# Rescheduling of the memory-row loads and of the x transposes within the memory key/value projection loop

A Trainium2 kernel in Tile, reviewed for correctness before it was run.

## The reference

~~~python
import jax, jax.numpy as jnp
from jax import lax
import numpy as np
D_MODEL = 1024
BATCH = 1
SEQ = 512
DEPTH = 1
N_HEADS_A = 8
N_KV_HEADS_A = 2
HEAD_DIM_A = 64
IDX_HEADS = 8
IDX_DIM = 64
TOPK_MAX = 256
Q_BLOCK = 128
CONV_CH = 512
CONV_WIDTH = 31
N_MEM = 256
MEM_HEADS = 4
MEM_HEAD_DIM = 128
N_BRANCHES = 3
N_GROUPS = 4
EXPERTS_PER_GROUP = 8
N_EXPERTS = N_GROUPS * EXPERTS_PER_GROUP
TOP_K_INNER = 2
D_FF_EXPERT = 256
ROPE_THETA = 10000.0
EPS = 1e-6
SPLIT_SIZES = (
    N_HEADS_A * HEAD_DIM_A,
    N_KV_HEADS_A * HEAD_DIM_A,
    N_KV_HEADS_A * HEAD_DIM_A,
    IDX_HEADS * IDX_DIM,
    IDX_DIM,
    IDX_HEADS,
    2 * CONV_CH,
    MEM_HEADS * MEM_HEAD_DIM,
    N_BRANCHES * D_MODEL,
)
IN_COLS = sum(SPLIT_SIZES)
kernel_name = "hybrid_dsa_conformer_memory_hiermoe"
def rmsnorm(x, g):
    xf = x.astype(jnp.float32)
    y = xf * lax.rsqrt(jnp.mean(xf * xf, axis=-1, keepdims=True) + EPS)
    return (y * g.astype(jnp.float32)).astype(x.dtype)
def layernorm(x, g, b):
    xf = x.astype(jnp.float32)
    mu = jnp.mean(xf, axis=-1, keepdims=True)
    var = jnp.mean(jnp.square(xf - mu), axis=-1, keepdims=True)
    y = (xf - mu) * lax.rsqrt(var + EPS)
    return (y * g.astype(jnp.float32) + b.astype(jnp.float32)).astype(x.dtype)
def rope(x, pos):
    d = x.shape[-1]
    half = d // 2
    inv = ROPE_THETA ** (-jnp.arange(half, dtype=jnp.float32) / half)
    ang = pos.astype(jnp.float32)[:, None] * inv[None, :]
    cos = jnp.cos(ang)[None, :, None, :]
    sin = jnp.sin(ang)[None, :, None, :]
    xf = x.astype(jnp.float32)
    x1, x2 = xf[..., :half], xf[..., half:]
    out = jnp.concatenate([x1 * cos - x2 * sin, x2 * cos + x1 * sin], axis=-1)
    return out.astype(x.dtype)
def dsa_attention(q, k, v, q_idx, k_idx, w_idx, topk):
    B, S = q.shape[0], q.shape[1]
    G = N_HEADS_A // N_KV_HEADS_A
    n_blocks = S // Q_BLOCK
    key_pos = jnp.arange(S)
    w_idx = w_idx.astype(jnp.float32) * (IDX_HEADS ** -0.5)
    scale = HEAD_DIM_A ** -0.5
    def block(i):
        start = i * Q_BLOCK
        qb = lax.dynamic_slice_in_dim(q, start, Q_BLOCK, axis=1)
        qib = lax.dynamic_slice_in_dim(q_idx, start, Q_BLOCK, axis=1)
        wib = lax.dynamic_slice_in_dim(w_idx, start, Q_BLOCK, axis=1)
        tpos = start + jnp.arange(Q_BLOCK)
        logits = jnp.einsum('bqhd,bsd->bqhs', qib, k_idx,
                            preferred_element_type=jnp.float32) * (IDX_DIM ** -0.5)
        score = jnp.einsum('bqh,bqhs->bqs', wib, jax.nn.relu(logits))
        causal = key_pos[None, :] <= tpos[:, None]
        score = jnp.where(causal[None], score, -jnp.inf)
        _, sel = lax.top_k(score, topk)
        valid = sel <= tpos[None, :, None]
        kg = jax.vmap(lambda kk, ii: kk[ii])(k, sel)
        vg = jax.vmap(lambda vv, ii: vv[ii])(v, sel)
        qg = qb.reshape(B, Q_BLOCK, N_KV_HEADS_A, G, HEAD_DIM_A)
        s = jnp.einsum('bqhgd,bqkhd->bqhgk', qg, kg,
                       preferred_element_type=jnp.float32) * scale
        s = jnp.where(valid[:, :, None, None, :], s, -jnp.inf)
        p = jax.nn.softmax(s, axis=-1)
        o = jnp.einsum('bqhgk,bqkhd->bqhgd', p.astype(vg.dtype), vg)
        return o.reshape(B, Q_BLOCK, N_HEADS_A * HEAD_DIM_A)
    out = lax.map(block, jnp.arange(n_blocks))
    return jnp.moveaxis(out, 0, 1).reshape(B, S, N_HEADS_A * HEAD_DIM_A)
def conformer_conv(conv_in, conv_w, conv_b, ln_g, ln_b):
    a, gte = jnp.split(conv_in, 2, axis=-1)
    u = a * jax.nn.sigmoid(gte)
    y = lax.conv_general_dilated(
        u, conv_w, window_strides=(1,), padding=[(CONV_WIDTH - 1, 0)],
        dimension_numbers=('NWC', 'WIO', 'NWC'), feature_group_count=CONV_CH)
    y = y + conv_b
    return jax.nn.silu(layernorm(y, ln_g, ln_b))
def memory_attention(q_m, mem, g_mem, w_mem_kv, g_qm, g_km):
    B, S = q_m.shape[0], q_m.shape[1]
    M = mem.shape[1]
    kv = jnp.einsum('bmd,dc->bmc', rmsnorm(mem, g_mem), w_mem_kv)
    k_m, v_m = jnp.split(kv, 2, axis=-1)
    k_m = rmsnorm(k_m.reshape(B, M, MEM_HEADS, MEM_HEAD_DIM), g_km)
    v_m = v_m.reshape(B, M, MEM_HEADS, MEM_HEAD_DIM)
    q = rmsnorm(q_m.reshape(B, S, MEM_HEADS, MEM_HEAD_DIM), g_qm)
    s = jnp.einsum('bshd,bmhd->bhsm', q, k_m,
                   preferred_element_type=jnp.float32) * (MEM_HEAD_DIM ** -0.5)
    p = jax.nn.softmax(s, axis=-1)
    o = jnp.einsum('bhsm,bmhd->bshd', p.astype(v_m.dtype), v_m)
    return o.reshape(B, S, MEM_HEADS * MEM_HEAD_DIM)
def hier_moe(h, w_rg, b_rg, w_re, b_re, w_up, w_down):
    T = h.shape[0]
    g_logits = (h @ w_rg + b_rg).astype(jnp.float32)
    p_g = jax.nn.softmax(g_logits, axis=-1)
    g_sel = jnp.argmax(g_logits, axis=-1)
    p_sel = jnp.take_along_axis(p_g, g_sel[:, None], axis=1)
    e_logits = (h @ w_re + b_re).astype(jnp.float32).reshape(T, N_GROUPS, EXPERTS_PER_GROUP)
    e_in = jnp.take_along_axis(e_logits, g_sel[:, None, None], axis=1)[:, 0]
    top_v, top_i = lax.top_k(e_in, TOP_K_INNER)
    w2 = jax.nn.softmax(top_v, axis=-1) * p_sel
    expert_id = g_sel[:, None] * EXPERTS_PER_GROUP + top_i
    combine = jnp.sum(jax.nn.one_hot(expert_id, N_EXPERTS, dtype=jnp.float32)
                      * w2[..., None], axis=1).astype(h.dtype)
    out = jnp.zeros_like(h)
    for n in range(N_EXPERTS):
        a, b = jnp.split(h @ w_up[n], 2, axis=-1)
        out = out + combine[:, n:n + 1] * ((jax.nn.silu(a) * b) @ w_down[n])
    return out
def setup_inputs(seed: int = 0) -> dict:
    key = jax.random.key(seed)
    ks = jax.random.split(key, 28)
    f32 = jnp.float32
    L = DEPTH
    def nrm(k, shape, fan_in):
        return jax.random.normal(k, shape, f32) * (fan_in ** -0.5)
    def gain(k, shape):
        return 1.0 + 0.05 * jax.random.normal(k, shape, f32)
    def small(k, shape, s):
        return s * jax.random.normal(k, shape, f32)
    return {
        "x": jax.random.normal(ks[0], (BATCH, SEQ, D_MODEL), f32),
        "mem": jax.random.normal(ks[1], (BATCH, N_MEM, D_MODEL), f32),
        "g_mix": gain(ks[2], (L, D_MODEL)),
        "w_in": nrm(ks[3], (L, D_MODEL, IN_COLS), D_MODEL),
        "b_gate": small(ks[4], (L, N_BRANCHES * D_MODEL), 0.02),
        "g_qa": gain(ks[5], (L, HEAD_DIM_A)),
        "g_ka": gain(ks[6], (L, HEAD_DIM_A)),
        "g_idx_k": gain(ks[7], (L, IDX_DIM)),
        "conv_w": nrm(ks[8], (L, CONV_WIDTH, 1, CONV_CH), CONV_WIDTH),
        "conv_b": small(ks[9], (L, CONV_CH), 0.02),
        "ln_g": gain(ks[10], (L, CONV_CH)),
        "ln_b": small(ks[11], (L, CONV_CH), 0.02),
        "g_mem": gain(ks[12], (L, D_MODEL)),
        "w_mem_kv": nrm(ks[13], (L, D_MODEL, 2 * MEM_HEADS * MEM_HEAD_DIM), D_MODEL),
        "g_qm": gain(ks[14], (L, MEM_HEAD_DIM)),
        "g_km": gain(ks[15], (L, MEM_HEAD_DIM)),
        "w_br_a": nrm(ks[16], (L, N_HEADS_A * HEAD_DIM_A, D_MODEL), N_HEADS_A * HEAD_DIM_A),
        "w_br_b": nrm(ks[17], (L, CONV_CH, D_MODEL), CONV_CH),
        "w_br_m": nrm(ks[18], (L, MEM_HEADS * MEM_HEAD_DIM, D_MODEL), MEM_HEADS * MEM_HEAD_DIM),
        "w_o": nrm(ks[19], (L, D_MODEL, D_MODEL), D_MODEL),
        "g_ffn": gain(ks[20], (L, D_MODEL)),
        "w_rg": nrm(ks[21], (L, D_MODEL, N_GROUPS), D_MODEL),
        "b_rg": small(ks[22], (L, N_GROUPS), 0.01),
        "w_re": nrm(ks[23], (L, D_MODEL, N_EXPERTS), D_MODEL),
        "b_re": small(ks[24], (L, N_EXPERTS), 0.01),
        "w_up": nrm(ks[25], (L, N_EXPERTS, D_MODEL, 2 * D_FF_EXPERT), D_MODEL),
        "w_down": nrm(ks[26], (L, N_EXPERTS, D_FF_EXPERT, D_MODEL), D_FF_EXPERT),
    }
def reference(x, mem, g_mix, w_in, b_gate, g_qa, g_ka, g_idx_k, conv_w, conv_b, ln_g, ln_b,
              g_mem, w_mem_kv, g_qm, g_km, w_br_a, w_br_b, w_br_m, w_o, g_ffn,
              w_rg, b_rg, w_re, b_re, w_up, w_down):
    B, S, D = x.shape
    topk = min(TOPK_MAX, S // 4)
    pos = jnp.arange(S, dtype=jnp.int32)
    split_points = []
    acc = 0
    for sz in SPLIT_SIZES[:-1]:
        acc += sz
        split_points.append(acc)
    for l in range(DEPTH):
        h = rmsnorm(x, g_mix[l])
        proj = jnp.einsum('bsd,dc->bsc', h, w_in[l])
        q_a, k_a, v_a, q_i, k_i, w_i, conv_in, q_m, gate_logits = jnp.split(
            proj, split_points, axis=-1)
        q_a = rope(rmsnorm(q_a.reshape(B, S, N_HEADS_A, HEAD_DIM_A), g_qa[l]), pos)
        k_a = rope(rmsnorm(k_a.reshape(B, S, N_KV_HEADS_A, HEAD_DIM_A), g_ka[l]), pos)
        v_a = v_a.reshape(B, S, N_KV_HEADS_A, HEAD_DIM_A)
        q_i = rope(q_i.reshape(B, S, IDX_HEADS, IDX_DIM), pos)
        k_i = rope(rmsnorm(k_i, g_idx_k[l])[:, :, None, :], pos)[:, :, 0, :]
        o_a = dsa_attention(q_a, k_a, v_a, q_i, k_i, w_i, topk)
        o_b = conformer_conv(conv_in, conv_w[l], conv_b[l], ln_g[l], ln_b[l])
        o_m = memory_attention(q_m, mem, g_mem[l], w_mem_kv[l], g_qm[l], g_km[l])
        gates = jax.nn.sigmoid((gate_logits + b_gate[l]).astype(jnp.float32)).astype(x.dtype)
        gates = gates.reshape(B, S, N_BRANCHES, D)
        merged = (gates[:, :, 0] * (o_a @ w_br_a[l])
                  + gates[:, :, 1] * (o_b @ w_br_b[l])
                  + gates[:, :, 2] * (o_m @ w_br_m[l]))
        x = x + merged @ w_o[l]
        h2 = rmsnorm(x, g_ffn[l]).reshape(B * S, D)
        moe = hier_moe(h2, w_rg[l], b_rg[l], w_re[l], b_re[l], w_up[l], w_down[l])
        x = x + moe.reshape(B, S, D)
    return x
_drawn_inputs = setup_inputs
def setup_inputs(seed=0):
    import zlib
    import numpy as np
    out = dict(_drawn_inputs(seed))
    spreads = {}
    factors = {'b_gate': 6.985,
     'g_qa': 3.334,
     'g_ka': 4.107,
     'ln_b': 11.698,
     'g_mem': 3.831,
     'g_qm': 5.763,
     'g_km': 5.743,
     'b_rg': 10.811,
     'b_re': 14.3,
     'conv_b': 6.149,
     'ln_g': 4.329,
     'g_ffn': 3.533}
    for name, (base, spread) in spreads.items():
        noise = np.random.default_rng([zlib.crc32(name.encode()), seed]).standard_normal(out[name].shape)
        drawn = base * np.exp(spread * noise) if base else spread * noise
        out[name] = __import__('jax').numpy.asarray(drawn.astype(out[name].dtype))
    for name, factor in factors.items():
        out[name] = (out[name] * factor).astype(out[name].dtype)
    return out
~~~

## The kernel before

This version passed the check below.

Parts that the change does not touch are left out, as marked.

~~~python
from contextlib import ExitStack
import numpy as np
import concourse.bass as bass
import concourse.tile as tile
from concourse import mybir
F32 = mybir.dt.float32
F32R = mybir.dt.float32r
F16 = mybir.dt.float16
BF16 = mybir.dt.bfloat16
I32 = mybir.dt.int32
U32 = mybir.dt.uint32
AF = mybir.ActivationFunctionType
ALU = mybir.AluOpType
AX = mybir.AxisListType
PSUM = bass.MemoryType.PSUM
DRAM = bass.MemoryType.DRAM
P = 128
D = 1024
S = 512
NT = S // P
KD = D // P
NH = 8
HD = 64
CC = 512
CW = 31
NM = 256
MH = 4
NG = 4
EPG = 8
NE = 32
FF = 256
NW = NE // 2
CAP = 64
EPS = 1e-6
BIG = 1.0e30
GONE = -3.0e38
NPRE = 4
JX = 9
def pair(j):
    e = (j // EPG) * 2 * EPG + j % EPG
    return e, e + EPG
TURN = list(range(NPRE, NW)) + list(range(NPRE))
TURN.insert(TURN.index(JX) + 2, NW)
EARLY = [e for j in TURN[:NPRE] for e in pair(j)]
ENGS = (mybir.EngineType.Pool, mybir.EngineType.Activation, mybir.EngineType.PE,
        mybir.EngineType.DVE, mybir.EngineType.SP)
C_OFF = {}
_n = 0
for _name, _w in (("ones", P), ("iota", P), ("iota32", NE), ("far", 1), ("rows", 6), ("pri", NG), ("tok", NT), ("tie", NE), ("grp", NE), ("late", NE),
                  ("ident", P), ("tri", P), ("diag", P), ("cos", NT * 32), ("sin", NT * 32)):
    C_OFF[_name] = (_n, _n + _w)
    _n += _w
C_KEEP = C_OFF["ident"][0]
C_COLS = _n
S_OFF = {}
_n = 0
for _name, _w in (("g_mix", KD), ("g_mem", KD), ("b_gate", 24), ("conv_b", 4), ("ln_g", 4), ("ln_b", 4),
                  ("g_qm", 1), ("g_km", 1), ("conv_w", 4 * CW), ("g_qa", HD), ("g_k", 3 * HD),
                  ("g_ffn", KD), ("b_r", 36), ("w_r", KD * 36), ("pad", 1)):
    S_OFF[_name] = (_n, _n + _w)
    _n += _w
S_COLS = _n
W_KEYS = ([(n, c) for c in range(4) for n in ("cg", "ca", "qm")] + [(n, k) for n in ("kv", "wo") for k in range(KD)]
          + [("pj", b, c) for b in range(3) for c in range(4)] + [("gt", b, c) for b in range(3) for c in range(8)]
          + [("rkv", i) for i in range(3)] + [(n, i) for n in ("rqi", "rqa") for i in range(4)])
RING = 3
SPLIT = 3
NFREE = 3
POOLED = 23
SLOTS = (["wn"] * NFREE + ["w3"] * 6 + ["w1"] * 6 + ["wx"] * 3 + ["ot"] * 4 + ["mg"] * 4
         + ["w"] * RING + ["wh", "wl", "xc", "wh", "wl", "wh", "wl"]
         + ["hw"] * 3 + ["hx"] * 2 + ["xc", "wg", "s5", "s5"])
AHEAD = 10
CONV_LOW = 1500
TOPK_LOW = 900
def build(nc, tc, I, O, dbg=None):
    V, A, G, T, SY = nc.vector, nc.scalar, nc.gpsimd, nc.tensor, nc.sync
    es = ExitStack()
    with es:
        cpool = es.enter_context(tc.tile_pool(name="cpool", bufs=1))
        wpool = es.enter_context(tc.tile_pool(name="wpool", bufs=RING))
        spool = es.enter_context(tc.tile_pool(name="spool", bufs=SPLIT))
        mpool = es.enter_context(tc.tile_pool(name="mpool", bufs=1))
        dpool = es.enter_context(tc.tile_pool(name="dpool", bufs=1, space=DRAM))
        h2d = dpool.tile([S, D], F32, name="h2d")
        def mark(label):
            if dbg and hasattr(dbg, "mark"):
                dbg.mark(label)
        xt0 = [mpool.tile([P, D], F32, name=f"x{t}", tag="mg", bufs=4) for t in range(NT)]
        p1a, p1b, pps = ExitStack(), ExitStack(), ExitStack()
        hp = es.enter_context(tc.tile_pool(name="hp", bufs=1, side="right"))
        bp = p1b.enter_context(tc.tile_pool(name="bp", bufs=1, side="right"))
        gp = p1a.enter_context(tc.tile_pool(name="gp", bufs=1))
        cst = cpool.tile([P, C_KEEP], F32, name="cst")
        csg = gp.tile([P, C_COLS - C_KEEP], F32, name="csg")
        sm = gp.tile([P, S_COLS], F32, name="sm")
        A.dma_start(sm[:, 0:2 * KD], I["sm"][:, 0:2 * KD])
        C = {k: cst[:, a:b] if b <= C_KEEP else csg[:, a - C_KEEP:b - C_KEEP] for k, (a, b) in C_OFF.items()}
        Q = {k: sm[:, a:b] for k, (a, b) in S_OFF.items()}
        ident = C["ident"]
        identr = cpool.tile([P, P], F32R, name="identr")
        tri16 = cpool.tile([P, 2 * P], BF16, name="tri16")
        nhalf = cpool.tile([P, 16], F32, name="nhalf")
        G.memset(nhalf, -0.5)
        def small(name, n, dt=F32, tag="small", bufs=16):
            return cpool.tile([P, n], dt, name=name, tag=tag, bufs=bufs)
        def split_into(wh, wl, w):
            A.copy(wh, w)
            V.tensor_sub(wl, w, wh.bitcast(F32))
        def raw_w(*key):
            w = wpool.tile([P, 1024], F32, name="w", tag="w")
            SY.dma_start(w, I["wp"][W_KEYS.index(key)])
            return w
        def split_w(w, n=1024):
            wh = spool.tile([P, 1024], F32R, name="wh", tag="wh")
            wl = spool.tile([P, 1024], F32R, name="wl", tag="wl")
            split_into(wh[:, :n], wl[:, :n], w[:, :n])
            return wh, wl
        def next_w(*key, n=1024):
            return split_w(raw_w(*key), n)
        def rsqrt(out, src, mul, add):
            V.tensor_scalar(out, src, mul, add, op0=ALU.mult, op1=ALU.add)
            G.tensor_tensor(out, out, nhalf[:, :out.shape[1]], op=ALU.pow)
        def evac_split(hi, lo, ps, scale=None):
            if scale is None:
                A.copy(hi, ps)
                V.tensor_sub(lo, ps, hi.bitcast(F32))
            else:
                A.activation(hi, ps, AF.Copy, scale=scale)
                V.scalar_tensor_tensor(lo, ps, scale, hi.bitcast(F32), op0=ALU.mult, op1=ALU.subtract)
        def mm3(ps, ah, al, bh, bl, first, last):
            T.matmul(ps, ah, bh, start=first, stop=False)
            T.matmul(ps, ah, bl, start=False, stop=False)
            T.matmul(ps, al, bh, start=False, stop=last)
        pp = pps.enter_context(tc.tile_pool(name="pp", bufs=1, space=PSUM))
        def mmt(name="mm"):
            return pp.tile([P, 512], F32, name=name, tag="mm", bufs=3)
        def pvt(name="pv"):
            return pp.tile([P, 512], F32, name=name, tag="pv", bufs=1)
        def sct(name="sc"):
            return pp.tile([P, 512], F32, name=name, tag="sc", bufs=2)
        def trt(dt=F32):
            return pp.tile([P, 512], dt, name="tr", tag="tr", bufs=2)
        BUFS = dict(A=8, B=8, gt=8, y=4, pt=5, ph=2, pl=2, ms=4)
        def g2(tag, name, dt=F32, shape=(P, 512)):
            pool = bp if tag in ("A", "B") else gp
            return pool.tile(list(shape), dt, name=name, tag=tag, bufs=BUFS[tag])
        def h_pairs(name):
            hi, lo = [], []
            for k in range(KD):
                if k >= 3:
                    x2 = hp.tile([P, 1024], F32R, name=f"{name}{k}", tag="hw" if k < 6 else "hx", bufs=3 if k < 6 else 2)
                    hi.append(x2[:, 0:512])
                    lo.append(x2[:, 512:1024])
                    continue
                tags = ("xh", "xl") if k < 2 else ("th", "ah")
                hi.append(hp.tile([P, 512], F32R, name=f"{name}h{k}", tag=tags[0], bufs=2 if k < 2 else 1))
                lo.append(hp.tile([P, 512], F32R, name=f"{name}l{k}", tag=tags[1], bufs=2 if k < 2 else 1))
            return hi, lo
        def ot_pair(name):
            return [[hp.tile([P, 2, S], F32R, name=f"{name}{v}{i}", tag="ot", bufs=4) for i in range(2)] for v in "hl"]
        conv_w = gp.tile([P, 4 * CW], F32, name="conv_wh")
        bgate = cpool.tile([P, 24], F32, name="bgate")
        lng = gp.tile([P, 8], F32, name="lng")
        gqk = gp.tile([P, 1], F32, name="gqk")
        b_r = cpool.tile([P, 36], F32, name="b_r")
        gwr = cpool.tile([P, KD * 36], F32, name="gwr")
        def rope_tables(g, name):
            t = gp.tile([P, NT, 4, 32], F32, name=name)
            cos = C["cos"].rearrange("p (t d) -> p t d", t=NT)
            sin = C["sin"].rearrange("p (t d) -> p t d", t=NT)
            g1 = g[:, None, 0:32].to_broadcast([P, NT, 32])
            g2_ = g[:, None, 32:64].to_broadcast([P, NT, 32])
            V.tensor_mul(t[:, :, 0, :], cos, g1)
            V.tensor_mul(t[:, :, 1, :], sin, g2_)
            V.tensor_mul(t[:, :, 2, :], cos, g2_)
            V.tensor_mul(t[:, :, 3, :], sin, g1)
            return t
        def sum_sq(ss, xt, on_act, tag="ms"):
            junk = g2(tag, "junk", BF16, (P, D))
            if on_act:
                A.activation(junk, xt, AF.Square, accum_out=ss)
            else:
                V.tensor_tensor_reduce(junk, xt, xt, scale=1.0, scalar=0.0, op0=ALU.mult, op1=ALU.add, accum_out=ss)
        mark("mem kv")
        kv_raw = [raw_w("kv", 0)]
        mx = [hp.tile([P, D], F32, name=f"m{i}", tag=("hx", "hw")[i // 2], bufs=2 + i // 2) for i in range(4)]
        SY.dma_start(mx[0], I["memt"][0])
        kv_raw.append(raw_w("kv", 1))
        SY.dma_start(mx[1], I["memt"][1])
        SY.dma_start(csg[:, 0:P], I["cst"][:, C_KEEP:C_KEEP + P])
        kv_raw.append(raw_w("kv", 2))
        mh = [g2("A", f"mh{k}", F32R) for k in range(4)]
        ml = [g2("A", f"ml{k}", F32R) for k in range(4)]
        for k in range(KD):
            o = (k % 2) * 256
            evac_split(mh[k // 2][:, o:o + 256], ml[k // 2][:, o:o + 256],
                       mx[k // 4][:, (k % 4) * 256:(k % 4 + 1) * 256], Q["g_mem"][:, k:k + 1])
        hh, hl = h_pairs("h")
        def transpose_x():
            for k in range(KD):
                ps = (trt if k % 2 == 0 else sct)()
                for t in range(NT):
                    T.transpose(ps[:, t * P:(t + 1) * P], xn[2 * t + k // 4][:, (k % 4) * P:(k % 4 + 1) * P], ident)
                evac_split(hh[k], hl[k], ps, Q["g_mix"][:, k:k + 1])
        kvp = [[mmt("kv00"), mmt("kv01")], [mmt("kv10"), pvt("kv11")]]
        xn, rm = [], []
        for k in range(KD):
            if k < NT:
                SY.dma_start(xt0[k], I["x"][k])
            elif k < NT + 2:
                SY.dma_start(mx[k - 2], I["mem"][k - NT])
            if k == 3:
                for t in range(NT):
                    ss = small("ss", 1)
                    sum_sq(ss, xt0[t], t != 1, "y")
                    rsqrt(ss, ss, 1.0 / D, EPS)
                    for i in range(2):
                        xn.append(g2("B", f"xn{t}{i}"))
                        V.tensor_scalar_mul(xn[-1], xt0[t][:, i * 512:(i + 1) * 512], ss)
            if k == 5:
                transpose_x()
            wh, wl = split_w(kv_raw[k] if k < RING else raw_w("kv", k))
            for m in range(2):
                o = (k % 2) * 256 + m * P
                ah, al = mh[k // 2][:, o:o + P], ml[k // 2][:, o:o + P]
                for n in range(2):
                    mm3(kvp[m][n], ah, al, wh[:, n * 512:(n + 1) * 512], wl[:, n * 512:(n + 1) * 512],
                        k == 0, k == KD - 1)
        SY.dma_start(sm[:, 2 * KD:], I["sm"][:, 2 * KD:])
        V.tensor_mul(gqk, Q["g_qm"], Q["g_km"])
        for m in range(2):
            rm.append(small("rm", 1, tag="rm", bufs=2))
            sum_sq(rm[m], mx[2 + m], True)
            rsqrt(rm[m], rm[m], 1.0 / D, EPS)
        vmh, vml, kn = [], [], []
        for m in range(2):
            kn.append(g2("ms", f"kn{m}"))
            vmh.append(g2("A", f"vmh{m}", F32R))
            vml.append(g2("A", f"vml{m}", F32R))
            sq = g2("ms", "ksq")
            A.activation(sq, kvp[m][0], AF.Square, scale=rm[m])
            evac_split(vmh[m], vml[m], kvp[m][1], rm[m])
            ss = small("kss", 4)
            V.reduce_sum(ss, sq.rearrange("p (h d) -> p h d", h=MH), axis=AX.X)
            rsqrt(ss, ss, 1.0 / P, EPS)
            V.tensor_scalar_mul(ss, ss, rm[m])
            V.tensor_mul(kn[m].rearrange("p (h d) -> p h d", h=MH), kvp[m][0].rearrange("p (h d) -> p h d", h=MH),
                         ss[:, :, None].to_broadcast([P, MH, P]))
        kmh = [g2("A", f"kmh{i}", F32R) for i in range(2)]
        kml = [g2("A", f"kml{i}", F32R) for i in range(2)]
        for i in range(2):
            ps = trt()
            for h in range(2):
                for m in range(2):
                    T.transpose(ps[:, (2 * h + m) * P:(2 * h + m + 1) * P],
                                kn[m][:, (2 * i + h) * P:(2 * i + h + 1) * P], ident)
            evac_split(kmh[i], kml[i], ps, gqk)
        A.copy(identr, ident)
        ident = identr.bitcast(F32)
        def cm_unit(ps, wh, wl, rh=None, rl=None, parts=1):
            rh, rl = rh or hh, rl or hl
            n = len(rh)
            for i in range(parts):
                for a, b in ((wh, rh), (wl, rh), (wh, rl)):
                    for k in range(i * n // parts, (i + 1) * n // parts):
                        T.matmul(ps, a[:, k * P:(k + 1) * P], b[k], start=(a is wh and b is rh and k == 0),
                                 stop=(b is rl and k == n - 1))
        mark("conv")
        U = [gp.tile([P, CW - 1 + S], F32, name=f"u{c}", tag="u", bufs=4) for c in range(4)]
        Y = [None] * 4
        def conv_tap(c, j):
            w = conv_w[:, c * CW + j:c * CW + j + 1]
            if j == 0:
                Y[c] = g2("y", f"y{c}")
                V.tensor_scalar(Y[c], U[c][:, 0:S], w, Q["conv_b"][:, c:c + 1], op0=ALU.mult, op1=ALU.add)
            else:
                V.scalar_tensor_tensor(Y[c], U[c][:, j:j + S], w, Y[c], op0=ALU.mult, op1=ALU.add)
        for c in range(4):
            ps = mmt()
            cm_unit(ps, *next_w("cg", c))
            if c == 0:
                V.tensor_scalar_mul(conv_w, Q["conv_w"], 0.5)
            th = g2("gt", "th")
            A.activation(th, ps, AF.Tanh, scale=0.5)
            ps = mmt()
            cm_unit(ps, *next_w("ca", c))
            G.memset(U[c][:, 0:CW - 1], 0.0)
            V.scalar_tensor_tensor(U[c][:, CW - 1:], th, 1.0, ps, op0=ALU.add, op1=ALU.mult)
            if c % 2 == 1:
                with tc.high_priority(offset=-CONV_LOW):
                    for j in range(CW):
                        conv_tap(c - 1, j)
                        conv_tap(c, j)
        SY.dma_start(cst, I["cst"][:, 0:C_KEEP])
        SY.dma_start(csg[:, P:], I["cst"][:, C_KEEP + P:])
        V.tensor_copy(tri16[:, 0:P], C["tri"])
        V.tensor_copy(tri16[:, P:2 * P], C["ones"])
        V.tensor_copy(b_r, Q["b_r"])
        V.tensor_scalar_mul(bgate, Q["b_gate"], 0.5)
        V.tensor_scalar_mul(lng[:, 0:4], Q["ln_g"], 0.5)
        V.tensor_scalar_mul(lng[:, 4:8], Q["ln_b"], 0.5)
        V.tensor_mul(gwr.rearrange("p (k e) -> p k e", k=KD), Q["w_r"].rearrange("p (k e) -> p k e", k=KD),
                     Q["g_ffn"][:, :, None].to_broadcast([P, KD, 36]))
        mark("mem attn")
        QM, PM = {}, {}
        def qm_unit(h):
            ps = mmt()
            cm_unit(ps, *next_w("qm", h))
            qh, ql = g2("B", f"qmh{h}", F32R), g2("B", f"qml{h}", F32R)
            sq = g2("ms", "qsq")
            A.activation(sq, ps, AF.Square)
            evac_split(qh, ql, ps)
            ssq = sct("ssq")
            for t in range(NT):
                T.matmul(ssq[:, t:t + 1], sq[:, t * P:(t + 1) * P], C["ones"][:, 0:1], start=True, stop=True)
            rs = small("rsm", NT, tag="rsm", bufs=2)
            rsqrt(rs, ssq[:, 0:NT], 1.0, P * EPS)
            QM[h] = qh, ql, rs
        def mem_s1(h):
            qh, ql, rs = QM.pop(h)
            ko = (h % 2) * 256
            kh, kl = kmh[h // 2][:, ko:ko + 256], kml[h // 2][:, ko:ko + 256]
            m, l = small("mx", NT, tag="at", bufs=6), small("lm", NT, tag="al", bufs=4)
            pts = []
            for i in range(2):
                s = sct("sm")
                for u in range(2):
                    o = (2 * i + u) * P
                    mm3(s[:, u * 256:(u + 1) * 256], qh[:, o:o + P], ql[:, o:o + P], kh, kl, True, True)
                s3 = s.rearrange("p (h w) -> p h w", h=2)
                c2 = slice(2 * i, 2 * i + 2)
                V.reduce_max(m[:, c2], s3, axis=AX.X)
                V.scalar_tensor_tensor(m[:, c2], m[:, c2], -1.0, rs[:, c2], op0=ALU.mult, op1=ALU.mult)
                pt = g2("B", "pm")
                for u in range(2):
                    c = 2 * i + u
                    A.activation(pt[:, u * 256:(u + 1) * 256], s3[:, u, :], AF.Exp, scale=rs[:, c:c + 1],
                                 bias=m[:, c:c + 1], accum_out=l[:, c:c + 1])
                V.reciprocal(l[:, c2], l[:, c2])
                for u in range(2):
                    c = 2 * i + u
                    V.tensor_scalar_mul(pt[:, u * 256:(u + 1) * 256], pt[:, u * 256:(u + 1) * 256], l[:, c:c + 1])
                pts.append(pt)
            PM[h] = pts
        omh, oml = ot_pair("om")
        def mem_s2(h):
            pts = PM.pop(h)
            pv = pvt("pvm")
            for b in range(2):
                ps = trt()
                for t in range(NT):
                    o = (t % 2) * 256 + b * P
                    T.transpose(ps[:, t * P:(t + 1) * P], pts[t // 2][:, o:o + P], ident)
                ph, pl = g2("ph", "pmh", F32R), g2("pl", "pml", F32R)
                evac_split(ph, pl, ps)
                mm3(pv, vmh[b][:, h * P:(h + 1) * P], vml[b][:, h * P:(h + 1) * P], ph, pl, b == 0, b == 1)
            evac_split(omh[h // 2][:, h % 2, :], oml[h // 2][:, h % 2, :], pv)
        def gate_unit(b, c):
            ps = mmt("gate")
            cm_unit(ps, *next_w("gt", b, c))
            t = g2("gt", "gt")
            A.activation(t, ps, AF.Tanh, scale=0.5, bias=bgate[:, b * 8 + c:b * 8 + c + 1])
            return t
        MG = [None] * 4
        def merged(c):
            if MG[c // 2] is None:
                MG[c // 2] = mpool.tile([P, 1024], F32, name=f"mg{c // 2}", tag="mg", bufs=4)
            return MG[c // 2][:, (c % 2) * 512:(c % 2 + 1) * 512]
        def proj_units(b, gates, oh, ol, post=None):
            for c2 in range(4):
                for i in range(2):
                    c = 2 * c2 + i
                    if len(gates) <= c:
                        gates.append(gate_unit(b, c))
                wh, wl = next_w("pj", b, c2)
                for i in range(2):
                    c = 2 * c2 + i
                    ps = mmt("proj")
                    cm_unit(ps, wh[:, i * 512:(i + 1) * 512], wl[:, i * 512:(i + 1) * 512],
                            [oh[k // 2][:, k % 2, :] for k in range(4)], [ol[k // 2][:, k % 2, :] for k in range(4)], 2)
                    g = gates[c]
                    if MG[c // 2] is None or b == 2:
                        V.scalar_tensor_tensor(merged(c), g, 1.0, ps, op0=ALU.add, op1=ALU.mult)
                    else:
                        V.scalar_tensor_tensor(g, g, 1.0, ps, op0=ALU.add, op1=ALU.mult)
                        V.tensor_add(merged(c), merged(c), g)
                    if post:
                        post(c)
        gm = []
        qm_unit(0)
        for h in range(MH + 1):
            if h < MH:
                mem_s1(h)
            if h + 1 < MH:
                qm_unit(h + 1)
            elif len(gm) < 4:
                gm.append(gate_unit(2, len(gm)))
            if h >= 1:
                mem_s2(h - 1)
            if len(gm) < 4 and h > 0:
                gm.append(gate_unit(2, len(gm)))
        first_we = []
        for i in range(NFREE):
            w = cpool.tile([P, 1024], F32, name="we", tag="wn", bufs=NFREE)
            SY.dma_start(w, I["we"][pair(TURN[0])[i % 2], i // 2])
            first_we.append(w)
        mark("A proj")
        def tm_group(cols, per, tiles, raws):
            ps = [mmt(f"tm{t}") if i < 3 else pvt(f"tm{t}") for i, t in enumerate(tiles)]
            k = 0
            while k < KD:
                nk = min(per, KD - k)
                wh, wl = next_w(raws, k // per, n=nk * cols)
                for j in range(nk):
                    for i, t in enumerate(tiles):
                        mm3(ps[i][:, 0:cols], hh[k][:, t * P:(t + 1) * P], hl[k][:, t * P:(t + 1) * P],
                            wh[:, j * cols:(j + 1) * cols], wl[:, j * cols:(j + 1) * cols], k == 0, k == KD - 1)
                    k += 1
            out = []
            for i, t in enumerate(tiles):
# ... lines 422 to 446 left out
        wix = gp.tile([P, 32], F32, name="wix")
# ... lines 448 to 500 left out
        QI = {}
# ... lines 502 to 507 left out
        def idx_scores(t):
            n = (t + 1) * P
            sc = gp.tile([P, CW - 1 + S], F32, name=f"score{t}", tag="u", bufs=4)[:, 0:n]
# ... lines 511 to 539 left out
        rsa = gp.tile([P, 32], F32, name="rsa")
        raws = tm_group(512, 2, range(NT), "rqa")
        QA = {}
# ... lines 543 to 584 left out
        PA = {}
# ... lines 586 to 652 left out
        ea = es.enter_context(tc.tile_pool(name="ea", bufs=1, reuse_waits="tile"))
        rp = es.enter_context(tc.tile_pool(name="rp", bufs=1, side="right", reuse_waits="tile"))
# ... lines 655 to 676 left out
        def fetch(count, behind=None):
            for n in range(len(fetched), min(len(fetched) + count, len(seq))):
                tag = slots[n % len(slots)]
                w = pools[tag].tile([P, 1024], F32, name="we", tag=tag, bufs=bufs[tag])
                if behind is not None and tag in ("ot", "mg", "s5"):
                    G.tensor_copy(w[:, 0:1], behind[:, 0:1])
                e, c = seq[n]
                (G if n < NFREE + POOLED else SY).dma_start(w, chunk(e, c))
                fetched.append(w)
        def expert_raw(e, c):
# ... lines 687 to 693 left out
        def eat(tag, name, bufs=1, dt=F32):
            return ea.tile([P, 1024], dt, name=name, tag=tag, bufs=bufs)
        x_v = I["xt"].rearrange("k p n -> p k n")
        X = []
        for c in range(KD // 2):
            xt = rp.tile([P, 2, S], F32, name=f"xr{c}", tag="xc", bufs=2)
            SY.dma_start(xt, x_v[:, 2 * c:2 * c + 2])
            X.append(xt)
        wo_raw = [raw_w("wo", c) for c in range(KD)]
# ... lines 703 to 715 left out
        def back(c, xs):
# ... lines 717 to 726 left out
            y3 = ys.rearrange("p (s t d) -> p s t d", s=2, t=NT)
            (SY if c >= KD - 2 else A).dma_start(h2d_v[:, :, c * P:(c + 1) * P], y3[:, 1])
            A.dma_start(out_v[:, :, c * P:(c + 1) * P], y3[:, 0])
        sqs = ea.tile([P, NT, KD], F32, name="sqs")
        XS = [None] * KD
# ... lines 732 to 780 left out
        _, L = r3("lgs", NT, 36)
# ... lines 782 to 804 left out
        WS = ea.tile([P, NT * NE], BF16, name="wsum")
        V.tensor_add(WS.rearrange("p (t e) -> p t e", t=NT), oh[:, :, 0, :], oh[:, :, 1, :])
        R = sct("rank")
# ... lines 808 to 810 left out
        V16 = ea.tile([P, 2 * NT, NE], F16, name="slot_tok")
        V.tensor_mul(V16.rearrange("p (t k) e -> p t k e", t=NT), oh,
                     C["tok"][:, :, None, None].to_broadcast([P, NT, 2, NE]))
        SLOT = cpool.tile([P, 2 * NT], F32, name="slot")
# ... lines 815 to 831 left out
        def slot_tokens(ps, pool, tag, n=NW):
            idx = pool.tile([P, n], I32, name=tag + "idx")
            V.tensor_scalar_add(idx, ps[:, 0:n], float(S))
            return idx
        def slot_scales(ps, pool, tag, n=NW):
            hr = pool.tile([P, n], F32, name=tag + "hr")
            V.tensor_copy(hr, ps[:, 0:n])
            wt = pool.tile([P, n], F32, name=tag + "wt")
            V.tensor_mul(wt, ps[:, n:2 * n], hr)
            return hr, wt
        RB = eat("s4b", "soh16", 2).bitcast(F16)
# ... lines 843 to 847 left out
        SLOTL = cpool.tile([P, 2 * NT], F32, name="slotl")
        V.tensor_scalar_add(SLOTL, SLOT, zero)
        i8f2 = cpool.tile([P, NT, 2], F32, name="picks")
# ... lines 851 to 862 left out
        w2 = cpool.tile([P, NT, 2], F32, name="w2")
# ... lines 864 to 869 left out
        eq = es.enter_context(tc.tile_pool(name="eq", bufs=1, space=PSUM, reuse_waits="tile"))
        def ht(tag, name, dt=F32):
            return hp.tile([P, 512], dt, name=name, tag=tag, bufs=2 if tag in ("xh", "xl") else 1)
# ... lines 873 to 880 left out
        XT = {}
        def order_experts():
            k8 = small("k8", 8)
            V.max(k8, key)
            most2, busyf = cpool.tile([P, 16], U32, name="most2"), small("busyf", 2)
# ... lines 886 to 905 left out
            ok, dd = cpool.tile([P, 2], F32, name="stays"), small("dd", 2)
# ... lines 907 to 925 left out
        H2 = cpool.tile([P, 2], F32, name="h2x")
        ORD = cpool.tile([P, NE], F32, name="order")
        ordi = cpool.tile([P, NE], I32, name="ordi")
        xrow = cpool.tile([P, 12], I32, name="xrow")
        VT = ea.tile([P, 2 * NT, 2, NE], F32, name="slot_val")
# ... lines 931 to 933 left out
        def place():
            oht = hp.tile([P, 512], F32, name="oht", tag="ah", bufs=1)
# ... lines 936 to 941 left out
            lists = eq.tile([P, 512], F32, name="lists2", tag="dn", bufs=2)
# ... lines 943 to 947 left out
            RT = eat("s4b", "soh", 2)
            one_hot(RT, SLOTL)
            scales = eq.tile([P, 512], F32, name="scales", tag="dn", bufs=2)
            scale_lists(scales, RT)
            return (midx,) + slot_scales(scales, cpool, "m")
        mxi = cpool.tile([P, NW + 1], I32, name="mxi")
        SLOT2 = cpool.tile([P, 2 * NT], F32, name="slot2")
        def further():
# ... lines 956 to 964 left out
            X16 = cpool.tile([P, 2 * NT, 2], F16, name="xtok")
            V.tensor_mul(X16.rearrange("p (t k) h -> p t k h", t=NT), mk,
                         C["tok"][:, :, None, None].to_broadcast([P, NT, 2, 2]))
            XV = cpool.tile([P, 2 * NT, 2, 2], F32, name="xval")
# ... lines 969 to 971 left out
            XB = eat("s4b", "soh16x", 2).bitcast(F16)
            one_hot(XB, beyond)
            extra = eq.tile([P, FF], F32, name="extra", tag="at", bufs=2)
            list_mm(extra[:, 0:1], XB, lambda i, h: X16[:, i, h:h + 1])
            xl = (slot_tokens(extra, cpool, "x", 1),)
            XR = eat("s4b", "sohx", 2)
            one_hot(XR, beyond)
            extra = eq.tile([P, FF], F32, name="extra2", tag="at", bufs=2)
            list_mm(extra[:, 0:2], XR, lambda i, h: XV[:, i, h, :])
            xl += slot_scales(extra, cpool, "x", 1)
            cn = eq.tile([P, FF], F32, name="count2", tag="at", bufs=2)
# ... lines 983 to 995 left out
        def window_x(j, hold=None):
            xt = [ht("xh", "xt"), ht("xl", "xt")]
            for i in range(2):
                ps = eq.tile([P, 512], F32R, name="xtr", tag="tr", bufs=2)
# ... lines 1000 to 1026 left out
        def act_t(ac, j):
            pt = eq.tile([P, FF], F32, name="atr", tag="at", bufs=2)
# ... lines 1029 to 1060 left out
        def down_all(b):
            yp = [eq.tile([P, 512], F32, name=f"dn{n}", tag="dn", bufs=2) for n in range(2)]
# ... lines 1063 to 1069 left out
        AC, AT = {}, {}
# ... lines 1071 to 1076 left out
        for b in range(NW + 1):
            ps = eq.tile([P, 512], F32, name="up", tag="up", bufs=2)
# ... lines 1079 to 1104 left out
        def extra_windows(j, sl):
            ids = [expert_at(e) for e in pair(j)]
            with tc.For_i(0, S // CAP - 1, 1):
                V.tensor_scalar_add(sl, sl, -float(CAP))
                ps = eq.tile([P, 512], F32, name="lists2", tag="tr", bufs=2)
# ... lines 1110 to 1114 left out
                ps = eq.tile([P, 512], F32, name="scales2", tag="tr", bufs=2)
# ... lines 1116 to 1120 left out
                ps = eq.tile([P, 512], F32, name="up", tag="up", bufs=2)
                def chunks(c):
                    ws = []
                    for e in ids:
                        w = rp.tile([P, 1024], F32, name="w3", tag="w3", bufs=6)
                        SY.dma_start(w, I["we"][bass.ds(e, 1), c].rearrange("o p n -> (o p) n"))
                        ws.append(w)
                    return ws
# ... lines 1129 to 1131 left out
                yp = [eq.tile([P, 512], F32, name=f"dn{n}", tag="dn", bufs=2) for n in range(2)]
# ... lines 1133 to 1136 left out
        with tc.If(most > CAP):
            for j in range(NW):
                cj = value(1 + j)
                with tc.If(cj > CAP):
                    sl = small("sl", 2 * NT, tag="sl", bufs=1)
                    V.tensor_copy(sl, SLOT2)
                    extra_windows(j, sl)
def layout(x, mem, g_mix, w_in, b_gate, g_qa, g_ka, g_idx_k, conv_w, conv_b, ln_g, ln_b, g_mem, w_mem_kv,
           g_qm, g_km, w_br_a, w_br_b, w_br_m, w_o, g_ffn, w_rg, b_rg, w_re, b_re, w_up, w_down):
    f = lambda a: np.ascontiguousarray(np.asarray(a))
# ... lines 1147 to 1191 left out
    sm = np.ascontiguousarray(np.concatenate([parts[k] for k in S_OFF], axis=1).astype(np.float32))
    x, mem = f(x)[0], f(mem)[0]
    return dict(x=x.reshape(NT, P, D), xt=np.ascontiguousarray(x.T).reshape(KD, P, S), mem=mem.reshape(2, P, D),
                memt=np.ascontiguousarray(mem.T.reshape(2, 4, P, 256).transpose(0, 2, 1, 3)).reshape(2, P, D), wp=wp, we=we, sm=sm,
                gf=f(g_ffn), cst=constants())
def constants():
# ... lines 1198 to 1213 left out
def kernel(**inputs):
# ... lines 1215 to 1218 left out
    I = {k[3:]: nc.dram_tensor(k, v.shape, mybir.dt.from_np(v.dtype), kind="ExternalInput").ap()
         for k, v in arrays.items()}
    O = {"out": nc.dram_tensor("out", (S, D), F32, kind="ExternalOutput").ap()}
# ... lines 1222 to 1226 left out
~~~

## The change

The key/value projection loop streams eight weight chunks and interleaves other loads with them. The two row-major `mem` tiles are needed only for the row statistics after the loop, so their DMAs move from trips 4 and 5 to trips 6 and 7, leaving the queue to `x` and the weights. The transposes that build `hh` and `hl` move from trip 5 to trip 6, giving the normalised `xn` tiles one more trip to be ready. The arithmetic and the tile set stay the same.

~~~diff
--- before.py
+++ after.py
@@ -207,19 +207,19 @@
         xn, rm = [], []
         for k in range(KD):
             if k < NT:
                 SY.dma_start(xt0[k], I["x"][k])
-            elif k < NT + 2:
-                SY.dma_start(mx[k - 2], I["mem"][k - NT])
+            elif k >= KD - 2:
+                SY.dma_start(mx[k - 4], I["mem"][k - KD + 2])
             if k == 3:
                 for t in range(NT):
                     ss = small("ss", 1)
                     sum_sq(ss, xt0[t], t != 1, "y")
                     rsqrt(ss, ss, 1.0 / D, EPS)
                     for i in range(2):
                         xn.append(g2("B", f"xn{t}{i}"))
                         V.tensor_scalar_mul(xn[-1], xt0[t][:, i * 512:(i + 1) * 512], ss)
-            if k == 5:
+            if k == 6:
                 transpose_x()
             wh, wl = split_w(kv_raw[k] if k < RING else raw_w("kv", k))
             for m in range(2):
                 o = (k % 2) * 256 + m * P
~~~

## The check

The check is the build for the chip, then a run in the instruction-level simulator with its race detector on. The run must end, and the outputs must be finite and agree with the reference within bounds. The ways it can end:

A. it passes
B. a data race: two accesses to the same memory (SBUF, PSUM or DRAM) that nothing orders, a PSUM bank conflict among them
C. a semaphore race: a wait that different increments can meet, or an increment or clear that is not ordered with a wait and can change what the wait sees
D. deadlock or hang: instructions wait on each other for ever, whether the build finds the cycle, the simulator stops, or the run times out
E. NaN or inf turns up in an output or on the way
F. wrong values: finite, but they differ from the reference by more than the check allows
G. a read of memory that was never written or still holds another tile's data, or an access out of bounds
H. the build refuses the kernel: no space, an operand or instruction that the hardware rules do not allow, or a check of the builder such as low-precision accumulation
I. the chip stops the program with an error

## The review, before the run

**Indices and values.** `mx[k - 4]` at k = 6, 7 gives `mx[2]`, `mx[3]`. `I["mem"][k - KD + 2]` gives rows 0 and 1. These are the same pairs as before, and `k < NT` does not overlap `k >= KD - 2`. `xn` is built at k == 3, before its use at k == 6. The values would be unchanged.

**Slots of tag "hw" (least trusted place).** `mx[2]` and `mx[3]` take tag `"hw"` with `bufs=3`. `h_pairs` gives `h3`, `h4`, `h5` the same tag and the same three slots. A slot is assigned at the first write, in code order within the tag.

- Before: the writes ran m2 (k=4), m3 (k=5), then `transpose_x()` in trip 5 wrote h3, h4, h5. The slots went to m2, m3, h3. Then h4 and h5 waited for m2 and m3, whose only reader is `sum_sq(rm[m], mx[2 + m], True)`. That reader needs nothing from `hh`, so it can be scheduled ahead.
- After: trip 6 writes m2, then `transpose_x()` writes h3, h4, h5. Only trip 7 writes m3. The slots go to m2, h3, h4. h5 takes m2's slot after `sum_sq(rm[0], mx[2])`. m3 is now fifth in line, with h3, h4, h5 holding all three slots, so its DMA must wait for one of them to be released.

**When is h3 released?** `hh[3]` and `hl[3]` are read by every `cm_unit` with default operands (`cg`, `ca`, `qm`, `gt`) and by `tm_group`. The release therefore comes after all of these. h4 and h5 have the same readers.

**Can those readers finish without m3?** Following the data:

- `sum_sq(rm[1], mx[3], True)` needs m3, and `rm[1]` follows from it.
- `rm[1]` feeds `sq`, `ss` and so `kn[1]`, and also `vmh[1]`.
- `kmh[i]` transposes `kn[m]` for both m, so all of `kmh` needs `rm[1]`.
- `mem_s1(0)` multiplies by `kmh[0]`, then writes its `pm` tiles in tag "B".
- `qm_unit(1)` follows `mem_s1(0)` in the code. Its `ssq` shares tag "sc" with the scores of `mem_s1(0)`, and its `qmh1` shares "B" with `pm`. First writes keep code order, so `qm_unit(1)` cannot finish before `mem_s1(0)`.

PSUM closes the cycle sooner. The "ms" tag's order is junk for `rm[0]`, junk for `rm[1]`, then the `ksq` and `kn` tiles. With junk for `rm[1]` stuck on m3, no `ksq` or `qsq` can be first written. `kv00` and `kv10` are therefore never evacuated, and they hold two of the three "mm" banks. `kv01` can be freed through `evac_split(vmh[0], ...)`, so the conv units can pass through that one bank. The `qm_unit(0)` result then keeps it, because its `A.activation(sq, ps, AF.Square)` needs an "ms" tile. All three "mm" banks are held, and `qm_unit(1)` and every `gate_unit` reading `hh[3]` cannot start.

The loop is: m3's DMA → release of h3, h4 or h5 → the remaining `qm`, `gt` and `tm_group` matmuls → `mem_s1(0)` / "ms" tiles → `rm[1]` → m3's DMA. Reordering ready work cannot break it, because every edge is a data dependence, a slot or the tag order. The builder should find it while assigning slots.

**Checked and found safe.**
- Tag "hx": m0 and m1 are read only by the `mh`/`ml` splits before the loop, so h6 and h7 get their slots.
- `transpose_x` alternates `trt` and `sct`, two banks each, separate from the `kvp` banks.
- The transposes' `ident` columns are loaded before the loop.
- `xt0` loads and the "y" junk tiles are untouched.
- Tile generates the semaphores and orders slot reuse, so the move adds no race or stale read.
- SBUF and PSUM footprints do not grow.
- Rounding, operands and engine choices are unchanged.

**Chances.** A 5%, B 0.5%, C 0.5%, D 91%, E 0.5%, F 0.5%, G 1%, H 0.5%, I 0.5%.

Forecast: D

## The result

The version deadlocked.

~~~text
DeadlockException: Deadlock detected!
Tile m3_105 (needed by I-369, InstDMACopy from kernel.py::212) is waiting for a slot of tag 'hw' of pool 'hp' (bufs=3); all of that tag's slots are held by h3_143, h4_144, h5_145.
Tile mm_932 (needed by I-939, InstMatmult from kernel.py::267) is waiting for a slot of tag 'mm' (without tag= or offset=, a tile's tag is its name) of pool 'pp' (bufs=3); all of that tag's slots are held by kv00_148, kv10_150, mm_855.
Tile wh_1149 (needed by I-1151, InstTensorCopy from kernel.py::108) is waiting for a slot of tag 'wh' (without tag= or offset=, a tile's tag is its name) of pool 'spool' (bufs=3); all of that tag's slots are held by wh_1012, wh_1084, wh_935.
Tile w_1344 (needed by I-1345, InstDMACopy from kernel.py::112) is waiting for a slot of tag 'w' (without tag= or offset=, a tile's tag is its name) of pool 'wpool' (bufs=3); all of that tag's slots are held by w_1147, w_1219, w_1284.
If the tiles on a line above must be live at the same time, raise bufs= for their tag or give some of them another tag.
  line 1222, in kernel: with tile.TileContext(nc) as tc:
~~~

## The repair

A later version passed the same check. Against the failing version:

~~~diff
--- before.py
+++ after.py
@@ -202,20 +202,21 @@
                 ps = (trt if k % 2 == 0 else sct)()
                 for t in range(NT):
                     T.transpose(ps[:, t * P:(t + 1) * P], xn[2 * t + k // 4][:, (k % 4) * P:(k % 4 + 1) * P], ident)
                 evac_split(hh[k], hl[k], ps, Q["g_mix"][:, k:k + 1])
         kvp = [[mmt("kv00"), mmt("kv01")], [mmt("kv10"), pvt("kv11")]]
         xn, rm = [], []
         for k in range(KD):
             if k < NT:
                 SY.dma_start(xt0[k], I["x"][k])
-            elif k >= KD - 2:
-                SY.dma_start(mx[k - 4], I["mem"][k - KD + 2])
+            elif k == KD - 2:
+                for m in range(2):
+                    SY.dma_start(mx[2 + m], I["mem"][m])
             if k == 3:
                 for t in range(NT):
                     ss = small("ss", 1)
                     sum_sq(ss, xt0[t], t != 1, "y")
                     rsqrt(ss, ss, 1.0 / D, EPS)
                     for i in range(2):
                         xn.append(g2("B", f"xn{t}{i}"))
                         V.tensor_scalar_mul(xn[-1], xt0[t][:, i * 512:(i + 1) * 512], ss)
             if k == 6:
~~~

## Why

**The fault.** Tag `"hw"` of pool `hp` has three slots and, in this part of the kernel, five tiles: `mx[2]`, `mx[3]`, and the k = 3, 4, 5 tiles of `h_pairs`. A tile takes its slot at its first write, and one tag's first writes keep code order.

In the version that passed, both `mem` loads (trips 4 and 5) precede `transpose_x()` in trip 5. The order is m2, m3, h3, h4, h5. h4 and h5 wait only for `sum_sq(rm[m], mx[2 + m], True)`, which needs nothing from `hh`.

In the failing version trip 6 loads m2 and then calls `transpose_x()`, and trip 7 loads m3. The order is m2, h3, h4, h5, m3. h5 takes m2's slot after `sum_sq(rm[0], ...)`. The message shows this state: m3_105 waits, with its DMA at line 212, and `h3_143`, `h4_144`, `h5_145` hold the slots.

**Why the holders never let go.** m3's write follows theirs in code, and most of their readers come later still: every default `cm_unit` and `tm_group`.

- `rm[1]` needs m3. Its `sum_sq` writes a junk tile of tag `"ms"`. The `ksq`, `kn` and `qsq` tiles have the same tag and are first written later, so none of them can start.
- `kv00` and `kv10` are read only by the `ksq` and `kn` instructions, so they keep two of the three `"mm"` banks. `kv01` is freed through `evac_split(vmh[0], ...)`, and it is absent from the holders. `kv00` needs only `rm[0]` by data, so its being held points to the `"ms"` order.
- The conv units pass through the one free bank. Then `qm_unit(0)` takes it and cannot run its `Square` into `qsq`.

**Check by counting.** Tiles and instructions appear to share one counter: `mm_932`, `wh_935` and `I-939` fit a unit that makes mm, w, a DMA, wh, wl, a copy, a subtract and then its first matmul.

From `mm_855`, one `qm_unit` is 45 numbers and `mem_s1` is 32, which gives 932. So `mm_855` is `qm_unit(0)` and `mm_932` is `qm_unit(1)`. With 27 for `mem_s2` and 33 for `gate_unit`, the held `wh_1012` and `wh_1084` are `qm_unit(2)` and the first `gate_unit`. The waiting `wh_1149` is `qm_unit(3)`.

The `wh` and `w` lines are therefore a backlog behind `mm_932`, not further causes. Adding slots to those two tags would not break the cycle (not run). `qm_unit(1)` reads `hh[3]` to `hh[5]`, so the loop closes: m3's load → release of h3, h4 or h5 → `qm_unit(1)` and later units → an `"mm"` bank → an `"ms"` tile → `sum_sq(rm[1], ...)` → m3's load.

**The repair.** `elif k == KD - 2:` with `for m in range(2)` issues both loads in trip 6, before `transpose_x()`. The `"hw"` order is m2, m3, h3, h4, h5 again, and h4 and h5 wait only for the two `sum_sq` calls. This is a cure: the cycle is gone, and no slot count or check changed.

The other half of the change, `if k == 6:`, stays in the passing repair, so moving the transposes one trip passes the check once both loads precede them. Rewriting the indices as `mx[2 + m]` and `I["mem"][m]` selects the same rows. Loading m2 in trip 6 was never at fault.

**Not settled.** Whether the cycle would still close without the shared `"ms"` tag is not run. By data alone, `mem_s1(0)` needs both `kn` tiles and hence `rm[1]`. Four `"hw"` slots might also pass, but that is not run and the space is not shown.

## On a chip

No program exists to run on a chip, because the build stops with the exception while it places slots. A program that carried the same waits would hang, since the Trainium skill's "Debugging Trainium Hangs" lists an unsatisfiable set of dependencies among the causes; beyond that nothing shown bears on a chip.

## The review in hindsight

The review named the fault and the right letter. The deciding step was listing the first writes of tag `"hw"` before and after the change: "m3 is now fifth in line, with h3, h4, h5 holding all three slots". It did not stop there. It asked whether the readers of those three tiles could finish without m3, and followed `rm[1]` to the `"ms"` order and the `"mm"` banks.

The prediction that `kv00`, `kv10` and the `qm_unit(0)` result hold the banks while `kv01` goes free matches the message's holders `kv00_148`, `kv10_150`, `mm_855`. The count from 855 to 932 identifies the last as `qm_unit(0)`. It also rightly left the later placement of `transpose_x` out of the cause. No real flaw shows against the result.

## What to carry to other kernels

When a load or a producer moves to another trip, write out the first writes of its tag in code order, before and after, against `bufs`. A short-lived tile that falls behind long-lived tiles holding every slot of its tag waits for the last reader of one of them. Then check whether any of those readers needs, through data, another tag's order or a PSUM bank, what the waiting tile feeds. Moving loads that share slots with a later phase as one group, ahead of that phase's first write, kept the order safe here.
